# A change to a kernel

A Trainium2 kernel in Tile. Each change is traced through the code before it is run; then its result is given, and at the end why.

## The inputs

From the reference program:

~~~python
D_MODEL = 2048
BATCH = 1
SEQ = 256
DEPTH = 1
HEAD_DIM = 128
RET_HEADS = 8
GDN_HEADS = 8
RET_WIDTH = RET_HEADS * HEAD_DIM
GDN_WIDTH = GDN_HEADS * HEAD_DIM
MIX_WIDTH = RET_WIDTH + GDN_WIDTH
D_FF = 5632
CHUNK = 64
CONV_K = 4
ROPE_THETA = 10000.0
EPS = 1e-6
N_IN = 4 * RET_WIDTH + 4 * GDN_WIDTH + 2 * GDN_HEADS
kernel_name = "hybrid_retention_gdn_macaron"
_drawn_inputs = setup_inputs
def setup_inputs(seed: int = 0) -> dict:
    key = jax.random.key(seed)
    ks = jax.random.split(key, 20)
    f32 = jnp.float32
    def nrm(k, shape, fan_in):
        return jax.random.normal(k, shape, f32) * fan_in ** -0.5
    def gain(k, shape):
        return 1.0 + 0.02 * jax.random.normal(k, shape, f32)
    x = jax.random.normal(ks[0], (BATCH, SEQ, D_MODEL), f32)
    positions = jnp.broadcast_to(jnp.arange(SEQ, dtype=jnp.int32), (BATCH, SEQ))
    dt = jnp.exp(jax.random.uniform(ks[10], (DEPTH, GDN_HEADS), f32, np.log(1e-3), np.log(1e-1)))
    return {
        "x": x,
        "positions": positions,
        "norm_ffn1_w": gain(ks[1], (DEPTH, D_MODEL)),
        "ffn1_w_gate": nrm(ks[2], (DEPTH, D_MODEL, D_FF), D_MODEL),
        "ffn1_w_up": nrm(ks[3], (DEPTH, D_MODEL, D_FF), D_MODEL),
        "ffn1_w_down": nrm(ks[4], (DEPTH, D_FF, D_MODEL), D_FF),
        "norm_mix_w": gain(ks[5], (DEPTH, D_MODEL)),
        "w_in": nrm(ks[6], (DEPTH, D_MODEL, N_IN), D_MODEL),
        "conv_w": nrm(ks[7], (DEPTH, CONV_K, 3 * GDN_WIDTH), CONV_K),
        "gdn_a_log": jnp.log(jax.random.uniform(ks[8], (DEPTH, GDN_HEADS), f32, 1.0, 16.0)),
        "gdn_dt_bias": dt + jnp.log(-jnp.expm1(-dt)),
        "gdn_norm_w": gain(ks[9], (DEPTH, HEAD_DIM)),
        "w_out": nrm(ks[11], (DEPTH, MIX_WIDTH, D_MODEL), MIX_WIDTH),
        "norm_ffn2_w": gain(ks[12], (DEPTH, D_MODEL)),
        "ffn2_w_gate": nrm(ks[13], (DEPTH, D_MODEL, D_FF), D_MODEL),
        "ffn2_w_up": nrm(ks[14], (DEPTH, D_MODEL, D_FF), D_MODEL),
        "ffn2_w_down": nrm(ks[15], (DEPTH, D_FF, D_MODEL), D_FF),
        "norm_final_w": gain(ks[16], (D_MODEL,)),
    }
def setup_inputs(seed=0):
    import zlib
    import numpy as np
    out = dict(_drawn_inputs(seed))
    spreads = {}
    factors = {'norm_ffn1_w': 5.081,
     'norm_mix_w': 2.872,
     'gdn_norm_w': 19.204,
     'norm_ffn2_w': 25.845,
     'norm_final_w': 24.518}
    for name, (base, spread) in spreads.items():
        noise = np.random.default_rng([zlib.crc32(name.encode()), seed]).standard_normal(out[name].shape)
        drawn = base * np.exp(spread * noise) if base else spread * noise
        out[name] = __import__('jax').numpy.asarray(drawn.astype(out[name].dtype))
    for name, factor in factors.items():
        out[name] = (out[name] * factor).astype(out[name].dtype)
    return out
~~~

## The kernel

This version passes the check below. Parts that the changes do not touch are left out, as marked.

~~~python
import math
from collections import deque
from contextlib import ExitStack
from functools import partial
from itertools import islice
import numpy as np
import concourse.bass as bass
import concourse.tile as tile
from concourse import mybir
from concourse._compat import with_exitstack
F32 = mybir.dt.float32
F32R = mybir.dt.float32r
AF = mybir.ActivationFunctionType
ALU = mybir.AluOpType
PSUM = bass.MemoryType.PSUM
P = 128
T = 256
NT = T // P
D = 2048
KD = D // P
FF = 5632
NB = 512
HD = 128
NH = 8
EPS = 1e-6
Q = 32
KEPT = 4
LEAD = 3
PAD = 8
NLEV = 7
HALF = P // 2
LEV0 = 5
B0 = 1 << LEV0
RET_W = NH * HD
O_RQ, O_RK, O_RV, O_RG = 0, RET_W, 2 * RET_W, 3 * RET_W
O_GQ, O_GK, O_GV, O_GZ = (4 * RET_W + i * RET_W for i in range(4))
O_AB = 8 * RET_W
N_IN = 8 * RET_W + 2 * NH
OUT_ORDER = [(4 * i + j, r0 + j) for i, r0 in enumerate((NH, NH + 4, 0, 4)) for j in range(4)]
C_ID = 0
C_U = C_ID + P
C_SL = C_U + P
C_LEV = C_SL + P
C_INVF = C_LEV + (NLEV - LEV0) * HALF
C_DEC = C_INVF + 64
C_END = C_DEC + NH * T
# ... lines 47 to 53 left out
    def level(k):
        b = 1 << k
        return (r // (2 * b) == s // (2 * b)) & (r % (2 * b) >= b) & (s % (2 * b) < b)
# ... lines 57 to 69 left out
def hybrid_layer(ctx: ExitStack, tc: tile.TileContext, a: dict, out: bass.AP):
    nc = tc.nc
    V, S, G, PE = nc.vector, nc.scalar, nc.gpsimd, nc.tensor
    E = mybir.EngineType
    const = ctx.enter_context(tc.tile_pool(name="const", bufs=1))
    keep = ctx.enter_context(tc.tile_pool(name="keep", bufs=1))
    small = ctx.enter_context(tc.tile_pool(name="small", bufs=2))
    wraw = ctx.enter_context(tc.tile_pool(name="wraw", bufs=4))
    wsp = ctx.enter_context(tc.tile_pool(name="wsp", bufs=4))
    acc = ctx.enter_context(tc.tile_pool(name="acc", bufs=4, space=PSUM))
    mx = ctx.enter_context(tc.tile_pool(name="mx", bufs=2, space=PSUM))
    cv = ctx.enter_context(tc.tile_pool(name="cv", bufs=1, space=PSUM))
    qd = ctx.enter_context(tc.tile_pool(name="qd", bufs=1, space=PSUM))
    x = keep.tile([P, NT, D], F32, name="x")
    xv = a["x"][0].rearrange("(t p) d -> p t d", p=P)
    ident = const.tile([P, P], F32, name="ident")
    nwt = const.tile([P, 3, KD], F32, name="nwt")
    xtv = a["xt"][:, 3 * KD:].rearrange("p (k t) -> p k t", t=T)
    cexp = {}
    for e in (-0.5, 0.5):
        t = const.tile([P, 1], F32, name=f"cexp{'n' if e < 0 else 'p'}")
        V.memset(t, e)
        cexp[e] = t
    S.copy(const.tile([P, 1], F32, name="act"), t)
    zero = small.tile([P, NB], F32, name="junk", bufs=1)
    V.memset(zero, 0.0)
    warm = mx.tile([P, NB], F32, name="mx")
    for n in (NB, NB - P):
        PE.matmul(warm[:, :n], lhsT=zero[:, :P], rhs=zero[:, :n], start=True, stop=True)
    xh = keep.tile([P, KD, T], F32R, name="xh")
    xl = keep.tile([P, KD, T], F32R, name="xl")
    def weight_piece(src, k, n, pool=wsp, both=None):
        raw = wraw.tile([P, k, n], F32, name="raw")
        nc.sync.dma_start(raw, src)
        if both is None:
            both = pool.tile([P, k, n], F32R, name="whi"), pool.tile([P, k, n], F32R, name="wlo")
        hi, lo = both
        S.copy(hi, raw)
        V.tensor_tensor(lo, raw, hi.bitcast(F32), ALU.subtract)
        return hi, lo
    def split(hi, lo, src):
        S.copy(hi, src)
        V.tensor_tensor(lo, src, hi.bitcast(F32), ALU.subtract)
    def triple(o, left, k, t, hi, lo, first, last):
        lh, ll = left(k)
        sh = lh[:, t * P:(t + 1) * P]
        sl = ll[:, t * P:(t + 1) * P]
        PE.matmul(o, lhsT=sh, rhs=hi, start=first, stop=False)
        PE.matmul(o, lhsT=sh, rhs=lo, start=False, stop=False)
        PE.matmul(o, lhsT=sl, rhs=hi, start=False, stop=last)
    def product_pieces(rows, w, c0, sizes=()):
        k, sizes = 0, list(sizes)
        while k < len(rows):
            n = sizes.pop(0) if sizes else 2
            r0 = rows[k][1]
            yield range(k, k + n), w[r0 * P:(r0 + n) * P, c0:c0 + NB].rearrange("(k p) f -> p k f", p=P)
            k += n
    class Stream:
        def __init__(self):
            self.plan, self.ready, self.at, self.lead = [], deque(), 0, 0
        def add(self, w, pieces, pool=None):
            self.plan += [(w, src, len(ks), pool) for ks, src in pieces]
        def take(self, w, n):
            while self.at < len(self.plan) and len(self.ready) <= self.lead:
                name, src, k, pool = self.plan[self.at]
                self.ready.append((name, k, weight_piece(src, k, NB, pools[pool] if pool else wsp)))
                self.at += 1
            name, k, parts = self.ready.popleft()
            assert (name, k) == (w, n)
            return parts
    stream, pools = Stream(), {}
    def whole(w, rows, c0, sizes=()):
        stream.add((w.tensor.name, c0), product_pieces(rows, w, c0, sizes))
    def product_units(left, w, rows, c0, sizes=()):
        accs = [acc.tile([P, NB], F32, name="acc") for _ in range(NT)]
        def units():
            for ks, _ in product_pieces(rows, w, c0, sizes):
                hi, lo = stream.take((w.tensor.name, c0), len(ks))
                for j, k in enumerate(ks):
                    for t in range(NT):
                        triple(accs[t], left, rows[k][0], t, hi[:, j, :], lo[:, j, :], k == 0, k == len(rows) - 1)
                        yield
        return accs, units()
    def staggered_product(left, w, rows, c0, kept):
        accs = [acc.tile([P, NB], F32, name="acc") for _ in range(NT)]
        pieces = list(product_pieces(rows, w, c0))
        split_pieces = {}
        def piece(i, t):
            if t == 0:
                split_pieces[i] = stream.take((w.tensor.name, c0), len(pieces[i][0]))
            hi, lo = split_pieces[i]
            for j, k in enumerate(pieces[i][0]):
                triple(accs[t], left, rows[k][0], t, hi[:, j, :], lo[:, j, :], k == 0, k == len(rows) - 1)
        lag = 2
        stream.lead = 1
# ... lines 165 to 175 left out
    def do_later():
        while later:
            later.popleft()()
    def beside(units, every=2):
        for i, _ in enumerate(units):
            if (i + 1) % every == 0 and i > 1 and later:
                later.popleft()()
    def product(*args, every=2):
        accs, units = product_units(*args)
        beside(units, every)
        return accs
    def x_left(k):
        return xh[:, k, :], xl[:, k, :]
    def vector_transposed(dst, src):
        dv = dst.rearrange("p n (t c) -> p t n c", t=NT)
        sv = src.rearrange("p t (n c) -> p t n c", c=P)
        def piece(r):
            for q in range(0, P, Q):
                V.transpose(dv[q:q + Q, :, :, r:r + Q], sv[r:r + Q, :, :, q:q + Q])
        return [partial(piece, r) for r in range(0, P, Q)]
    def square_sum(ssq, b, t):
        junk = small.tile([P, NB], F32, name="junk", bufs=1)
        S.activation(junk, x[:, t, b * NB:(b + 1) * NB], AF.Square, accum_out=ssq[:, t, b:b + 1])
    def norm_tile(i, k, xt, early=False):
        w = nwt[:, i, k:k + 1]
        hi, lo = xh[:, k, :], xl[:, k, :]
        if early:
            V.tensor_scalar_mul(hi, xt, w)
        else:
            S.mul(hi, xt, w)
        V.scalar_tensor_tensor(lo, xt, w, hi.bitcast(F32), ALU.mult, ALU.subtract)
    def norm_pair(i, k):
        pt = mx.tile([P, 2, T], F32, name="mx")
        for j in range(2):
            for t in range(NT):
                PE.transpose(pt[:, j, t * P:(t + 1) * P], x[:, t, (k + j) * P:(k + j + 1) * P], ident)
        for j in range(2):
            norm_tile(i, k + j, pt[:, j, :])
    def norm_block(ssq, i, b, xt=None):
        kb = NB // P
        ks = range(b * kb, (b + 1) * kb)
        def squares():
            for t in range(NT):
                square_sum(ssq, b, t)
        if xt is None:
            return [partial(norm_pair, i, k) for k in ks[::2]] + [squares]
        return (vector_transposed(xt, x[:, :, b * NB:(b + 1) * NB]) + [partial(norm_tile, i, k, xt[:, k - ks[0], :]) for k in ks]
                + [squares])
    def power(dst, src, e, w):
        G.tensor_tensor(dst, src, cexp[e][:, 0:1].broadcast_to([P, w]), ALU.pow)
    def row_factor(ssq):
        w = ssq.shape[1]
        r = small.tile([P, w], F32, name="rms")
        V.tensor_reduce(r, ssq, mybir.AxisListType.X, ALU.add)
        V.tensor_scalar(r, r, 1.0 / D, EPS, ALU.mult, ALU.add)
        q = small.tile([P, w], F32, name="rfac")
        power(q, r, -0.5, w)
        return q
    def ffn(idx, factor, after, lead=None):
# ... lines 235 to 239 left out
        with (tc.manual_schedule(engines={E.PE, E.DVE, E.Activation}), tc.tile_pool(name=f"ffn{idx}", bufs=1) as hp, tc.tile_pool(name=f"ffe{idx}", bufs=1) as ep,
              tc.tile_pool(name=f"wlast{idx}", bufs=KEPT) as wl):
            pools["last"] = wl
            if idx == 1:
                hp.tile([P, PAD], F32, name="pad")
            hh = hp.tile([P, len(halves[0]) * kb, T], F32R, name="hh")
            hl = hp.tile([P, len(halves[0]) * kb, T], F32R, name="hl")
            def h_left(k):
                return hh[:, k, :], hl[:, k, :]
            for hf in halves:
                rows = [(k, k) for k in range(KD)]
                for i, b in enumerate(hf):
# ... lines 252 to 265 left out
                    sg = ep.tile([P, NT, NB], F32, name="sg", bufs=4 - idx)
# ... lines 267 to 269 left out
                    h = ep.tile([P, NT, NB], F32, name="h", bufs=4 - idx)
                    for t in range(NT):
                        V.scalar_tensor_tensor(h[:, t, :], u[t], rf[:, t:t + 1], sg[:, t, :], ALU.mult, ALU.mult)
                    ht = ep.tile([P, kb, T], F32, name="ht")
                    later.extend(vector_transposed(ht, h))
                    for j in range(0, kb, 2):
                        ks = slice(i * kb + j, i * kb + j + 2)
                        later.append(partial(split, hh[:, ks, :], hl[:, ks, :], ht[:, j:j + 2, :]))
                r0 = hf[0] * kb
                rows = [(k, r0 + k) for k in range(len(hf) * kb)]
                last = hf is halves[1]
                for b in range(nout):
                    if last and idx == 2 and b == nout - 1:
                        o = staggered_product(h_left, wd, rows, b * NB, KEPT)
                    else:
                        o = product(h_left, wd, rows, b * NB)
                    for t, ot in enumerate(o):
                        xs = x[:, t, b * NB:(b + 1) * NB]
                        V.scalar_tensor_tensor(xs, ot, 0.5, xs, ALU.mult, ALU.add)
                        if last:
                            after(b, t, ep)
    def rows_of(k0, n):
        return [(k, k0 + k) for k in range(n)]
    def ffn_plan(idx, lead):
        wg, wu, wd = a[f"ffn{idx}_w_gate"][0], a[f"ffn{idx}_w_up"][0], a[f"ffn{idx}_w_down"][0]
        nblk, nout, kb = FF // NB, D // NB, NB // P
        halves = [range(0, (nblk + 1) // 2), range((nblk + 1) // 2, nblk)]
        for hf in halves:
            for b in hf:
                if b == 0 and lead:
                    g = list(product_pieces(rows_of(0, KD), wg, 0, (1, 1)))
                    u = list(product_pieces(rows_of(0, KD), wu, 0))
                    gn, un = (wg.tensor.name, 0), (wu.tensor.name, 0)
                    stream.add(gn, g[:1])
                    g = g[1:]
                    for i in range(len(u)):
                        stream.add(gn, g[i:i + 1])
                        stream.add(un, u[i:i + 1])
                else:
                    whole(wg, rows_of(0, KD), b * NB)
                    whole(wu, rows_of(0, KD), b * NB)
            rows = rows_of(hf[0] * kb, len(hf) * kb)
            for b in range(nout):
                if idx == 2 and hf is halves[1] and b == nout - 1:
                    pieces = list(product_pieces(rows, wd, b * NB))
                    stream.add((wd.tensor.name, b * NB), pieces[:-KEPT])
                    stream.add((wd.tensor.name, b * NB), pieces[-KEPT:], "last")
                else:
                    whole(wd, rows, b * NB)
    def mixer_plan():
        wi, wo = a["w_in"][0], a["w_out"][0]
        half = RET_W // 2
        for c0 in ([O_GK, O_GQ, O_GV, O_GZ, O_RQ] + [o + half for o in (O_GK, O_GQ, O_GV)]
                   + [O_RK, O_GZ + half, O_RV, O_RG] + [o + half for o in (O_RQ, O_RK, O_RV, O_RG)]):
            whole(wi, rows_of(0, KD), c0)
        pair = [list(product_pieces(OUT_ORDER, wo, b * NB)) for b in range(2)]
        first = 3 * len(pair[0]) // 4
        for part in (slice(0, first), slice(first, None)):
            for b in range(2):
                stream.add((wo.tensor.name, b * NB), pair[b][part])
        for b in range(2, D // NB):
            whole(wo, OUT_ORDER, b * NB)
    ffn_plan(1, True)
    mixer_plan()
    ffn_plan(2, False)
    ssqs = [small.tile([P, NT, D // NB], F32, name=f"ssq{i}", bufs=1) for i in range(4)]
    params = ExitStack()
    par = params.enter_context(tc.tile_pool(name="par", bufs=1))
    cst = par.tile([P, C_DEC - P], F32, name="cst")
    alog = par.tile([P, NH], F32, name="alog")
    dtb = par.tile([P, NH], F32, name="dtb")
    gnw = par.tile([P, HD], F32, name="gnw")
    cw = par.tile([P, 24, 4], F32, name="cw")
    posi = par.tile([P, NT], mybir.dt.int32, name="posi")
    def start(k, pool):
        xt = pool.tile([P, 2, T], F32, name="h", bufs=3)
        if k == 0:
            first = pool.tile([P, 3 * KD + T], F32, name="h", bufs=3)
            nc.scalar.dma_start(first, a["xt"][:, :3 * KD + T])
            V.tensor_copy(nwt.rearrange("p i k -> p (i k)"), first[:, :3 * KD])
        n = 2 if k else 1
        (nc.sync if k else nc.scalar).dma_start(xt[:, 2 - n:], xtv[:, k + 2 - n:k + 2, :])
        for j in range(2):
            norm_tile(0, k + j, xt[:, j, :] if k + j else first[:, 3 * KD:], k + j == 0)
        b, r = divmod(k, NB // P)
        if r:
            cs = slice(b * NB, (b + 1) * NB)
            nc.sync.dma_start(x[:, :, cs], xv[:, :, cs])
        elif b:
            for t in range(NT):
# ... lines 360 to 367 left out
    def to_mixer(b, t, pool):
        if t == NT - 1:
            later.extend(norm_block(ssqs[1], 1, b, None if b == D // NB - 1 else pool.tile([P, NB // P, T], F32, name="ht")))
    def first_factor():
        for t in range(NT):
            square_sum(ssqs[0], D // NB - 1, t)
        return row_factor(ssqs[0])
    ffn(1, first_factor, to_mixer, start)
    with tc.manual_schedule(engines={E.PE, E.DVE, E.Activation}), tc.tile_pool(name="gd", bufs=1) as gd:
        gd.tile([P, PAD], F32, name="pad")
        def mixed_out(o, b, xt=None):
            for t in range(NT):
                xs = x[:, t, b * NB:(b + 1) * NB]
                V.tensor_tensor(xs, o[t], xs, ALU.add)
            later.extend(norm_block(ssqs[2], 2, b, xt))
        env = dict(x_left=x_left, ident=ident, mx=mx, cv=cv, qd=qd, product=product, product_units=product_units, power=power,
# ... lines 384 to 388 left out
    with tc.tile_pool(name="nrm2", bufs=1) as nrm:
        nw = nrm.tile([P, D], F32, name="normw")
# ... lines 391 to 411 left out
def mixer(tc, a, gd, env):
    nc = tc.nc
    V, S, G, PE = nc.vector, nc.scalar, nc.gpsimd, nc.tensor
    x_left, ident, mx, cv, qd, power = (env[k] for k in ("x_left", "ident", "mx", "cv", "qd", "power"))
# ... lines 416 to 418 left out
    GH = 4
    NG = NH // GH
    GW = GH * HD
    with ExitStack() as ctx:
        rt = ctx.enter_context(tc.tile_pool(name="rt", bufs=1))
        mk = ctx.enter_context(tc.tile_pool(name="mk", bufs=1))
        sm = ctx.enter_context(tc.tile_pool(name="sm", bufs=1))
        pb = ctx.enter_context(tc.tile_pool(name="pb", bufs=2))
        dr = ctx.enter_context(tc.tile_pool(name="dr", bufs=2, space=bass.MemoryType.DRAM))
        cst, alog, dtb, gnw, cw, posi = env["params"]
        def C(o, n=P):
            return cst[:, o - P:o - P + n]
        U, SL = C(C_U), C(C_SL)
        ones = mk.tile([P, 1], F32, name="ones")
        V.memset(ones, 1.0)
        chains, convs, side = deque(), deque(), deque()
        waits = {id(lane): 0 for lane in (chains, convs, side)}
        def advance():
            for lane in (chains, convs, side):
                waits[id(lane)] -= 1
                while waits[id(lane)] <= 0 and lane:
                    n = next(lane[0], None)
                    if n is None:
                        lane.popleft()
                    else:
                        waits[id(lane)] = n
        def run(units):
            for _ in units:
                advance()
        def until(done):
            while not done():
                advance()
        held = set()
        def hold(name):
            while name in held:
                yield 1
            held.add(name)
        rf, pes, read, PES = [], [], set(), 2
        def evacuated(col, dst=None, func=AF.Copy, free=None):
            ps, units = product_units(x_left, w_in, rows, col)
            run(units)
            if dst is None:
                until(lambda: len(pes) < PES or id(pes[-PES]) in read)
                dst = pb.tile([P, NT, NB], F32, name="pe", bufs=PES)
                pes.append(dst)
            else:
                until(free)
                dst = dst()
            for t in range(NT):
                S.activation(dst[:, t, :], ps[t], func, scale=rf[0][:, t:t + 1])
            return dst
        cosT = mk.tile([P, NT, 64], F32, name="cosT")
        sinT = mk.tile([P, NT, 64], F32, name="sinT")
        g = mk.tile([P, NT, NH], F32, name="g")
        g2 = mk.tile([P, 2, NT, NH], F32R, name="g2")
        slr = mk.tile([P, P], F32R, name="slr")
        S.copy(slr, SL)
        beta = mk.tile([P, NT, NH], F32, name="beta")
        eg = mk.tile([P, NT + 1, NH], F32, name="eg")
        kdl = eg[:, NT, :]
        def gates_chain():
# ... lines 480 to 483 left out
            wab = gd.tile([P, KD, 2, 2 * NH], F32R, name="wab", tag="ml")
            weight_piece(src, KD, 2 * NH, both=(wab[:, :, 0, :], wab[:, :, 1, :]))
            yield 8
            abt = mx.tile([P, 512], F32, name="mx")
# ... lines 488 to 491 left out
            abc = gd.tile([4 * NH, T], F32, name="abc", tag="st")
            S.copy(abc, abt[:4 * NH, :T])
            yield 2
            ab = mx.tile([P, NT, 4 * NH], F32, name="mx")
            ab2 = sm.tile([P, NT, 4 * NH], F32, name="ab2")
# ... lines 497 to 500 left out
            sab = sm.tile([P, NT, 2 * NH], F32, name="sab")
            V.tensor_tensor(sab, ab2[:, :, :2 * NH], ab2[:, :, 2 * NH:], ALU.add)
            z = sm.tile([P, NT, NH], F32, name="z")
            for t in range(NT):
                V.tensor_tensor(z[:, t, :], sab[:, t, :NH], dtb, ALU.add)
            az = sm.tile([P, NT, NH], F32, name="az")
# ... lines 507 to 509 left out
            eb = sm.tile([P, NT, NH], F32, name="eb")
            S.activation(eb, sab[:, :, NH:], AF.Exp, scale=-1.0)
            ea = sm.tile([P, NH], F32, name="ea")
# ... lines 513 to 524 left out
            gp = mx.tile([P, 512], F32, name="mx")
# ... lines 526 to 529 left out
        def rotary_chain():
            posf = sm.tile([P, NT], F32, name="posf")
            V.tensor_copy(posf, posi)
            ang = sm.tile([P, NT, 64], F32, name="ang")
# ... lines 534 to 542 left out
            turns = sm.tile([P, NT, 64], F32, name="turns")
            th = sm.tile([P, NT, 64], F32R, name="th")
            tl = sm.tile([P, NT, 64], F32, name="tl")
            for _ in range(2):
# ... lines 547 to 550 left out
                for part in parts:
                    yield 4
                    for tx in (th.bitcast(F32), tl):
                        V.scalar_tensor_tensor(ang, tx, -part, ang, ALU.mult, ALU.add)
            yield 2
            V.tensor_scalar(ang, ang, -math.pi, math.pi, ALU.max, ALU.min)
# ... lines 557 to 559 left out
            V.scalar_tensor_tensor(ang, ang, -1.0, ang, ALU.mult, ALU.min)
            V.tensor_scalar(ang, ang, math.pi / 2, None, ALU.add)
            yield 2
            S.activation(cosT, ang, AF.Sin)
        def bc(ap, n=P):
            return ap.unsqueeze(2).broadcast_to([P, ap.shape[1], n])
        def conv_chain(src, ct0, dst):
            yield from hold("y")
            y = pb.tile([P, GH, T], F32, name="y", bufs=1)
            for i in range(0, GH, 2):
                pt = cv.tile([P, 2, T], F32, name="cv")
                for j in range(2):
                    for t in range(NT):
                        PE.transpose(pt[:, j, t * P:(t + 1) * P], src[:, t, (i + j) * P:(i + j + 1) * P], ident)
                for j in range(2):
                    S.mul(y[:, i + j, :], pt[:, j, :], cw[:, ct0 + i + j, 3:4])
                if i + 2 == GH:
                    read.add(id(src))
                yield 2
                for j in range(2):
                    w = cw[:, ct0 + i + j, :]
                    yy = y[:, i + j, :]
                    for lag in (1, 2, 3):
                        V.scalar_tensor_tensor(yy[:, lag:], pt[:, j, :T - lag], w[:, 3 - lag:4 - lag], yy[:, lag:],
                                               ALU.mult, ALU.add)
                    yield 3
            S.activation(dst(), y, AF.Silu)
            held.discard("y")
        def tokens(src, c):
            pt = mx.tile([P, GH, P], F32, name="mx")
            for j in range(GH):
                PE.transpose(pt[:, j, :], src[:, j, c * P:(c + 1) * P], ident)
            return pt
        def square_sums(pt, dst):
            junk = sm.tile([P, P], F32, name="junk")
            for j in range(GH):
                S.activation(junk, pt[:, j, :], AF.Square, accum_out=dst[:, j:j + 1])
        def four(f):
            pt = mx.tile([P, GH, P], F32, name="mx")
            for j in range(GH):
                lhsT, rhs = f(j)
                PE.matmul(pt[:, j, :], lhsT=lhsT, rhs=rhs, start=True, stop=True)
            return pt
        def b4(ap):
            return ap.unsqueeze(1).broadcast_to([P, 4, ap.shape[1]])
        gates, mixed = {}, []
        def delta_chain(gi, ins):
            hs = gi * GH
            while "vT" not in ins:
                yield 1
            kq, vT = ins["kq"], ins["vT"]
            kT, qT = kq[:, :, 0, :], kq[:, :, 1, :]
            dec = gd.tile([P, GH, NT, P], F32, name="dec")
            for h0 in range(0, GH, 2):
                gu = [gd.tile([P, 4, P], F32R, name="gu", tag="Pm", bufs=2) for _ in range(2)]
                for i in range(8):
                    h, c = hs + h0 + i % 4 // 2, i % 2
                    V.tensor_scalar_mul(gu[i // 4][:, i % 4, :], U, g2[:, i // 4, c, h:h + 1].bitcast(F32))
                yield 4
                dp = mx.tile([P, 4, P], F32, name="mx")
                for i in range(2):
                    PE.matmul(dp, lhsT=slr, rhs=gu[i], start=i == 0, stop=i == 1)
                dv = dec[:, h0:h0 + 2].rearrange("p h c t -> p (h c) t")
                S.activation(dv, dp, AF.Exp)
                G.tensor_tensor(dv, dv, U.unsqueeze(1).broadcast_to([P, 4, P]), ALU.mult)
            yield 2
            ss = sm.tile([P, 2, NT * GH], F32, name="ss")
            kd = gd.tile([P, GH, P], F32, name="kd")
            for c in range(NT):
                if c:
                    yield 3
                pt = tokens(kT, c)
                square_sums(pt, ss[:, 0, c * GH:(c + 1) * GH])
                if c == 0:
                    V.tensor_tensor(kd, pt, bc(kdl[:, hs:hs + GH]), ALU.mult)
            for c in range(NT):
                yield 3
                square_sums(tokens(qT, c), ss[:, 1, c * GH:(c + 1) * GH])
            yield 3
            V.tensor_scalar(ss, ss, EPS, None, ALU.add)
            nk = sm.tile([P, NT * GH], F32, name="nk")
            power(nk, ss[:, 0, :], 0.5, NT * GH)
            ck = sm.tile([P, NT, GH], F32, name="ck")
            V.reciprocal(ck, ss[:, 0, :].rearrange("p (a b) -> p a b", a=NT))
            V.tensor_tensor(ck, ck, beta[:, :, hs:hs + GH], ALU.mult)
            vh = gd.tile([P, NT, GH, P], F32, name="vh")
            for c in range(NT):
                yield 2
                V.tensor_tensor(vh[:, c], tokens(vT, c), bc(nk[:, c * GH:(c + 1) * GH]), ALU.mult)
            Nt = gd.tile([P, GH, NT, P], F32, name="Nt")
            At = gd.tile([P, GH, NT, P], F32, name="At")
            for j in range(GH):
                yield 3
                pt = mx.tile([P, NT, 2, P], F32, name="mx")
                for c in range(NT):
                    PE.matmul(pt[:, c], lhsT=kT[:, j, c * P:(c + 1) * P], rhs=kq[:, j, :, c * P:(c + 1) * P],
                              start=True, stop=True)
                for c in range(NT):
                    V.scalar_tensor_tensor(Nt[:, j, c, :], pt[:, c, 0, :], ck[:, c, j:j + 1], dec[:, j, c, :],
                                           ALU.mult, ALU.mult)
                V.tensor_tensor(At[:, j], pt[:, :, 1, :], dec[:, j], ALU.mult)
            Ntf = Nt.rearrange("p h c t -> p (h c) t")
            quads = [slice(q, q + 4) for q in range(0, GH * NT, 4)]
            def quad(f, m=P):
                pt = qd.tile([P, 4, HALF], F32, name="qd")
                for i in range(4):
                    yield 1
                    lhsT, rhs = f(i)
                    PE.matmul(pt[:m, i, :], lhsT=lhsT, rhs=rhs, start=True, stop=True)
                return pt[:m]
            NM, BS, RS = GH * NT, P // B0, P // (GH * NT * (P // B0))
            BP = NM * BS
            Nd = gd.tile([P, NM, B0], F32, name="Nd", tag="st")
            for q in range(0, P, B0):
                G.tensor_copy(Nd[q:q + B0], Ntf[q:q + B0, :, q:q + B0])
            nd = dr.tile([NM, P, B0], F32, name="nd")
            nc.gpsimd.dma_start(nd.rearrange("m p c -> p m c"), Nd)
            Ub = gd.tile([P, B0, B0], F32, name="Ub", tag="X")
            Yb = gd.tile([P, B0 // RS, B0], F32, name="Yb")
            G.memset(Yb, 0.0)
            for r in range(RS):
                G.memset(Yb[r * BP:(r + 1) * BP].rearrange("p a c -> p (a c)")[:, r::B0 + RS], 1.0)
            for r in range(RS):
                nc.gpsimd.dma_start(Ub[r * BP:(r + 1) * BP].rearrange("p j c -> p (j c)"),
                                    nd.rearrange("m (b j) c -> (m b) (j c)", j=B0))
            Y = gd.tile([P, NM, P], F32, name="Y")
            G.memset(Y, 0.0)
            yield 28
            for j in range(B0 - 1):
                w, n = B0 - 1 - j, j // RS + 1
                yn = gd.tile([P, 3 * B0], F32, name="yn")
                yv = yn[:, :n * w].rearrange("p (i c) -> p i c", c=w)
                V.tensor_tensor(yv, Ub[:, j:j + 1, j + 1:].broadcast_to([P, n, w]), Yb[:, :n, j:j + 1].broadcast_to([P, n, w]), ALU.mult)
                V.tensor_tensor(Yb[:, :n, j + 1:], Yb[:, :n, j + 1:], yv, ALU.subtract)
                yield 1
            yield 1
            yd = dr.tile([NM, P, B0], F32, name="yd")
            for r in range(RS):
                nc.gpsimd.dma_start(yd.rearrange("m (b a r) c -> r (m b) a c", b=BS, r=RS)[r], Yb[r * BP:(r + 1) * BP])
            Yd = gd.tile([P, NM, B0], F32, name="Yd", tag="st")
            nc.gpsimd.dma_start(Yd, yd.rearrange("m p c -> p m c"))
            yield 32
            for i, q in enumerate(range(0, P, B0)):
                (S.copy, V.tensor_copy)[i % 2](Y[q:q + B0, :, q:q + B0], Yd[q:q + B0])
            yield 2
            X = gd.tile([P, NM, P], F32, name="X")
            for sl in quads:
                V.transpose(X[:, sl].rearrange("p i c -> p (i c)"), Y[:, sl].rearrange("p i c -> p (i c)"))
            for lev in range(LEV0, NLEV):
# ... lines 709 to 713 left out
                for sl, Xl in zip(quads, left):
                    pms.append(gd.tile([P, 4, HALF], F32, name="Pm", bufs=2))
                    d = yield from quad(lambda i: (Ntf[:, sl.start + i, :], Xl[:, i]))
                    V.tensor_tensor(pms[-1], d, msk, ALU.mult)
                if lev < NLEV - 1:
                    for sl, Xl, Pm in zip(quads, left, pms):
                        d = yield from quad(lambda i: (Y[:, sl.start + i, :], Pm[:, i, :]))
                        V.tensor_tensor(Xl, Xl, d.rearrange("p i (n b) -> p i n b", b=b), ALU.subtract)
                    yield 1
                    for sl in quads:
                        for n in range(0, P, 2 * b):
                            top, low = slice(n, n + b), slice(n + b, n + 2 * b)
                            V.transpose(Y[top, sl, low], X[low, sl, top])
                else:
                    for sl, Pm in zip(quads, pms):
                        Yr = Y[:HALF, sl, HALF:]
                        d = yield from quad(lambda i: (Pm[:, i, :], Y[:, sl.start + i, HALF:]), HALF)
                        V.tensor_tensor(Yr, Yr, d, ALU.subtract)
            Yv = Y.rearrange("p (h c) t -> p h c t", c=NT)
            w = gd.tile([P, NT, GH, P], F32, name="w", tag="X")
            o = gd.tile([P, NT, GH, P], F32, name="o", tag="Nt")
            st = gd.tile([P, GH, P], F32, name="st")
# ... lines 736 to 742 left out
            ks = gd.tile([P, GH, P], F32, name="ks", tag="Pm", bufs=2)
# ... lines 744 to 752 left out
            sq = gd.tile([P, NT * GH, P], F32, name="sq", tag="Y")
            S.activation(sq, of, AF.Square)
            yield 3
            so = sm.tile([P, NT * GH], F32, name="so")
            V.tensor_reduce(so, sq, mybir.AxisListType.X, ALU.add)
            V.tensor_scalar(so, so, 1.0 / HD, None, ALU.mult)
            V.scalar_tensor_tensor(so, ss[:, 1, :], EPS * HD, so, ALU.mult, ALU.add)
            fac = sm.tile([P, NT * GH], F32, name="fac")
            power(fac, so, -0.5, NT * GH)
            yield 7
            zs = gates[gi]
            for c in range(NT):
                for j in range(GH):
                    i = c * GH + j
                    mj = zs[:, c, j * HD:(j + 1) * HD]
                    V.scalar_tensor_tensor(mj, of[:, i, :], fac[:, i:i + 1], mj, ALU.mult, ALU.mult)
        def delta_gate(gi):
            gates[gi] = zs = evacuated(O_GZ + gi * GW, partial(mk.tile, [P, NT, NB], F32, name="gate"), AF.Silu,
                                       lambda: gi == 0 or id(gates[0]) in read)
            for c in range(NT):
                zv = zs[:, c, :].rearrange("p (h e) -> p h e", h=GH)
                G.tensor_tensor(zv, zv, gnw.unsqueeze(1).broadcast_to([P, GH, HD]), ALU.mult)
        def delta_products(gi, ins):
            hs, cs = gi * GH, gi * GW
            def kq(part):
                if part == 0:
                    ins["kq"] = gd.tile([P, GH, 2, T], F32, name="kq", bufs=2)
                return ins["kq"][:, :, part, :]
            def vT():
                ins["vT"] = gd.tile([P, GH, T], F32, name="vT", tag="ml")
                return ins["vT"]
            convs.append(conv_chain(evacuated(O_GK + cs), 8 + hs, partial(kq, 0)))
            convs.append(conv_chain(evacuated(O_GQ + cs), hs, partial(kq, 1)))
            convs.append(conv_chain(evacuated(O_GV + cs), 16 + hs, vT))
        def mixed_chain(r0, src, tags):
            if isinstance(src, list):
                while len(src) < 2:
                    yield 1
                src = src[0]
            if len(tags) == 1:
                both = gd.tile([P, 2, GH, T], F32R, name=f"m{r0}", tag=tags[0], bufs=2)
                parts = both[:, 0], both[:, 1]
            else:
                parts = [gd.tile([P, GH, T], F32R, name=f"m{n}{r0}", tag=tag) for n, tag in zip("hl", tags)]
            mixed.append((r0, *parts))
            for i in range(0, GH, 2):
                yield 4
                pt = mx.tile([P, 2, T], F32, name="mx")
                for j in range(2):
                    for t in range(NT):
                        PE.transpose(pt[:, j, t * P:(t + 1) * P], src[:, t, (i + j) * P:(i + j + 1) * P], ident)
                split(parts[0][:, i:i + 2], parts[1][:, i:i + 2], pt)
            read.add(id(src))
        def rotated_chain(src, dst):
            yield from hold("y")
            r = pb.tile([P, NT, GH, 2, 64], F32, name="y", bufs=1)
            t2 = pb.tile([P, NT, GH, 2, 64], F32, name="sq", bufs=1)
            sv = src.rearrange("p t (h a d) -> p t h a d", h=GH, a=2)
            for t in range(NT):
                cb = cosT[:, t, :].unsqueeze(1).unsqueeze(1).broadcast_to([P, GH, 2, 64])
                sb = sinT[:, t, :].unsqueeze(1).broadcast_to([P, GH, 64])
                G.tensor_tensor(t2[:, t, :, 0, :], sv[:, t, :, 1, :], sb, ALU.mult)
                G.tensor_tensor(t2[:, t, :, 1, :], sv[:, t, :, 0, :], sb, ALU.mult)
                V.tensor_tensor(r[:, t], sv[:, t], cb, ALU.mult)
            read.add(id(src))
            yield 8
            for t in range(NT):
                V.tensor_tensor(r[:, t, :, 0, :], r[:, t, :, 0, :], t2[:, t, :, 0, :], ALU.subtract)
                V.tensor_tensor(r[:, t, :, 1, :], r[:, t, :, 1, :], t2[:, t, :, 1, :], ALU.add)
            yield 6
            rv = r.rearrange("p t h a d -> p t h (a d)")
            for i in range(0, GH, 2):
                pt = mx.tile([P, 2, T], F32, name="mx")
                for j in range(2):
                    for t in range(NT):
                        PE.transpose(pt[:, j, t * P:(t + 1) * P], rv[:, t, i + j, :], ident)
                S.copy(dst[:, i:i + 2, :], pt)
                if i + 2 == GH:
                    held.discard("y")
                yield 2
        def retention_chain(hs, qT, kT, v, gate):
            rd = rt.tile([P, GH, T], F32, name="rd")
            nc.sync.dma_start(rd.rearrange("p h t -> p (h t)"), a["cst"][:, C_DEC + hs * T:C_DEC + (hs + GH) * T])
            yield 4
            scs = []
            for j in range(GH):
                yield 2
                sc = rt.tile([P, 384], F32, name="sc", bufs=4)
                pt = mx.tile([P, 512], F32, name="mx")
                PE.matmul(pt[:, 0:T], lhsT=kT[:, j, 0:P], rhs=qT[:, j, :], start=True, stop=True)
                PE.matmul(pt[:, T:T + P], lhsT=kT[:, j, P:], rhs=qT[:, j, P:], start=True, stop=True)
                V.tensor_tensor(sc[:, :T], pt[:, :T], rd[:, j, :], ALU.mult)
                V.tensor_tensor(sc[:, T:], pt[:, T:T + P], rd[:, j, :P], ALU.mult)
                scs.append(sc)
            yield 5
            op = [mx.tile([P, GH, P], F32, name="mx") for _ in range(NT)]
            o = rt.tile([P, NT, GH, P], F32, name="rd")
            for j in range(GH):
                vj = slice(j * HD, (j + 1) * HD)
                PE.matmul(op[0][:, j, :], lhsT=scs[j][:, 0:P], rhs=v[:, 0, vj], start=True, stop=True)
            for j in range(GH):
                vj = slice(j * HD, (j + 1) * HD)
                PE.matmul(op[1][:, j, :], lhsT=scs[j][:, P:T], rhs=v[:, 0, vj], start=True, stop=False)
                PE.matmul(op[1][:, j, :], lhsT=scs[j][:, T:], rhs=v[:, 1, vj], start=False, stop=True)
            for t in range(NT):
                S.copy(o[:, t], op[t])
            done.append(hs)
            yield 3
            mv = sm.tile([P, NT * GH, 2], F32, name="mv")
            for t in range(NT):
                yield 3
                for j in range(GH):
                    bs = sm.tile([P, 6], F32, name="bs", bufs=4)
                    V.bn_stats(bs, o[:, t, j, :])
                    V.bn_aggr(mv[:, t * GH + j, :], bs)
            ve = sm.tile([P, NT * GH], F32, name="ve")
            V.tensor_scalar(ve, mv[:, :, 1], EPS, None, ALU.add)
            rs = sm.tile([P, NT * GH], F32, name="rs")
            power(rs, ve, -0.5, NT * GH)
            yield 5
            for t in range(NT):
                yield 2
                for j in range(GH):
                    i = t * GH + j
                    V.tensor_scalar(o[:, t, j, :], o[:, t, j, :], mv[:, i, 0:1], rs[:, i:i + 1],
                                    ALU.subtract, ALU.mult)
            yield 2
            while not gate:
                yield 2
            mg = gate[0]
            for t in range(NT):
                V.tensor_tensor(mg[:, t, :], o[:, t].rearrange("p h e -> p (h e)"), mg[:, t, :], ALU.mult)
            gate.append(None)
        def rotated(col, name):
            src = evacuated(col)
            dst = rt.tile([P, GH, T], F32, name=name)
            side.append(rotated_chain(src, dst))
            return dst
        def retention_products(gi, qT, between=None):
            hs, cs = gi * GH, gi * GW
            kT = rotated(O_RK + cs, "rkT")
            if between:
                between()
            v = evacuated(O_RV + cs, partial(rt.tile, [P, NT, NB], F32, name="rv"), free=lambda: len(done) == gi)
            gate = []
            side.append(retention_chain(hs, qT, kT, v, gate))
            gate.append(evacuated(O_RG + cs, None, AF.Silu))
            return gate
        done = []
        ins = [{}, {}]
        side.append(rotary_chain())
        chains.append(gates_chain())
        chains.append(delta_chain(0, ins[0]))
        delta_products(0, ins[0])
        delta_gate(0)
        chains.append(mixed_chain(NH, gates[0], ["kq"]))
        q0 = rotated(O_RQ, "rqT")
        delta_products(1, ins[1])
        chains.append(delta_chain(1, ins[1]))
        r0 = retention_products(0, q0, lambda: delta_gate(1))
        chains.append(mixed_chain(NH + GH, gates[1], ["X", "Y"]))
        chains.append(mixed_chain(0, r0, ["At", "Nt"]))
        r1 = retention_products(1, rotated(O_RQ + GW, "rqT"))
        chains.append(mixed_chain(GH, r1, ["vh", "ml"]))
        def m_left(k):
            return tuple(p[:, k % 4, :] for p in mixed[k // 4][1:])
        pair = [product_units(m_left, a["w_out"][0], OUT_ORDER, b * NB) for b in range(2)]
        for _, units in pair:
            run(islice(units, 3 * GH * NT))
        until(lambda: not chains and not convs and not side)
        for b, (o, units) in enumerate(pair):
            env["beside"](units, 3)
            env["mixed_out"](o, b, pb.tile([P, NB // P, T], F32, name="y" if b else "sq", bufs=1))
        for b in range(2, D // NB):
            o = product(m_left, a["w_out"][0], OUT_ORDER, b * NB, every=3)
            last = b == D // NB - 1
            env["mixed_out"](o, b, None if last else pb.tile([P, NB // P, T], F32, name="y", bufs=1))
_INS = ["x", "positions", "norm_ffn1_w", "ffn1_w_gate", "ffn1_w_up", "ffn1_w_down", "norm_mix_w", "w_in", "conv_w",
        "gdn_a_log", "gdn_dt_bias", "gdn_norm_w", "w_out", "norm_ffn2_w", "ffn2_w_gate", "ffn2_w_up", "ffn2_w_down",
        "norm_final_w"]
def kernel(**inputs):
    import concourse.bacc as _bacc
    from concourse.bass_utils import run_bass_kernel_spmd as _run
    nc = _bacc.Bacc("TRN2", target_bir_lowering=False, num_devices=1)
    host = {n: np.ascontiguousarray(inputs[n]) for n in _INS}
    norms = [host.pop(n)[0] for n in ("norm_ffn1_w", "norm_mix_w", "norm_ffn2_w")]
# ... lines 939 to 944 left out
    for name, v in host.items():
        arrays[f"in_{name}_dram"] = v
        args[name] = nc.dram_tensor(f"in_{name}_dram", v.shape, mybir.dt.from_np(v.dtype), kind="ExternalInput").ap()
    out = nc.dram_tensor("out_0_dram", (1, T, D), F32, kind="ExternalOutput").ap()
# ... lines 949 to 953 left out
~~~

## The check

Each version is built for the chip and then run in the instruction-level simulator with its race detector on. The run must end, and the outputs must be finite and agree with the reference within bounds. A version can fail by a data race, a semaphore race, a deadlock, NaN or inf, wrong values, a read of memory that it has not written, or a refusal by the build. The simulator fills memory that was never written with NaN and refuses most reads of bytes that still belong to an earlier tile. Tile gives a tile its slot at its first write; tiles of one tag take their slots in the order in which the code first writes them, while other ready work may be reordered; a deadlock over slots is found when the kernel is built.

## Change 1, to the kernel above

~~~diff
--- before.py
+++ after.py
@@ -323,10 +323,10 @@
                    + [O_RK, O_GZ + half, O_RV, O_RG] + [o + half for o in (O_RQ, O_RK, O_RV, O_RG)]):
             whole(wi, rows_of(0, KD), c0)
         pair = [list(product_pieces(OUT_ORDER, wo, b * NB)) for b in range(2)]
-        first = 3 * len(pair[0]) // 4
-        for part in (slice(0, first), slice(first, None)):
+        n = len(pair[0]) // 4
+        for i in range(0, len(pair[0]), n):
             for b in range(2):
-                stream.add((wo.tensor.name, b * NB), pair[b][part])
+                stream.add((wo.tensor.name, b * NB), pair[b][i:i + n])
         for b in range(2, D // NB):
             whole(wo, OUT_ORDER, b * NB)
     ffn_plan(1, True)
@@ -602,7 +602,7 @@
             return pt
         def b4(ap):
             return ap.unsqueeze(1).broadcast_to([P, 4, ap.shape[1]])
-        gates, mixed = {}, []
+        gates, mixed, made = {}, [], []
         def delta_chain(gi, ins):
             hs = gi * GH
             while "vT" not in ins:
@@ -675,7 +675,7 @@
             nd = dr.tile([NM, P, B0], F32, name="nd")
             nc.gpsimd.dma_start(nd.rearrange("m p c -> p m c"), Nd)
             Ub = gd.tile([P, B0, B0], F32, name="Ub", tag="X")
-            Yb = gd.tile([P, B0 // RS, B0], F32, name="Yb")
+            Yb = gd.tile([P, B0 // RS, B0], F32, name="Yb", tag="Pm", bufs=2)
             G.memset(Yb, 0.0)
             for r in range(RS):
                 G.memset(Yb[r * BP:(r + 1) * BP].rearrange("p a c -> p (a c)")[:, r::B0 + RS], 1.0)
@@ -803,6 +803,7 @@
                         PE.transpose(pt[:, j, t * P:(t + 1) * P], src[:, t, (i + j) * P:(i + j + 1) * P], ident)
                 split(parts[0][:, i:i + 2], parts[1][:, i:i + 2], pt)
             read.add(id(src))
+            made.append(r0)
         def rotated_chain(src, dst):
             yield from hold("y")
             r = pb.tile([P, NT, GH, 2, 64], F32, name="y", bufs=1)
@@ -833,30 +834,27 @@
         def retention_chain(hs, qT, kT, v, gate):
             rd = rt.tile([P, GH, T], F32, name="rd")
             nc.sync.dma_start(rd.rearrange("p h t -> p (h t)"), a["cst"][:, C_DEC + hs * T:C_DEC + (hs + GH) * T])
+            o = v.rearrange("p t (h e) -> p t h e", h=GH)
             yield 4
-            scs = []
-            for j in range(GH):
-                yield 2
-                sc = rt.tile([P, 384], F32, name="sc", bufs=4)
-                pt = mx.tile([P, 512], F32, name="mx")
-                PE.matmul(pt[:, 0:T], lhsT=kT[:, j, 0:P], rhs=qT[:, j, :], start=True, stop=True)
-                PE.matmul(pt[:, T:T + P], lhsT=kT[:, j, P:], rhs=qT[:, j, P:], start=True, stop=True)
-                V.tensor_tensor(sc[:, :T], pt[:, :T], rd[:, j, :], ALU.mult)
-                V.tensor_tensor(sc[:, T:], pt[:, T:T + P], rd[:, j, :P], ALU.mult)
-                scs.append(sc)
-            yield 5
-            op = [mx.tile([P, GH, P], F32, name="mx") for _ in range(NT)]
-            o = rt.tile([P, NT, GH, P], F32, name="rd")
-            for j in range(GH):
-                vj = slice(j * HD, (j + 1) * HD)
-                PE.matmul(op[0][:, j, :], lhsT=scs[j][:, 0:P], rhs=v[:, 0, vj], start=True, stop=True)
-            for j in range(GH):
-                vj = slice(j * HD, (j + 1) * HD)
-                PE.matmul(op[1][:, j, :], lhsT=scs[j][:, P:T], rhs=v[:, 0, vj], start=True, stop=False)
-                PE.matmul(op[1][:, j, :], lhsT=scs[j][:, T:], rhs=v[:, 1, vj], start=False, stop=True)
-            for t in range(NT):
-                S.copy(o[:, t], op[t])
-            done.append(hs)
+            for j0 in range(0, GH, 2):
+                scs = []
+                for j in range(j0, j0 + 2):
+                    yield 2
+                    sc = rt.tile([P, 384], F32, name="sc", bufs=2)
+                    pt = mx.tile([P, 512], F32, name="mx")
+                    PE.matmul(pt[:, 0:T], lhsT=kT[:, j, 0:P], rhs=qT[:, j, :], start=True, stop=True)
+                    PE.matmul(pt[:, T:T + P], lhsT=kT[:, j, P:], rhs=qT[:, j, P:], start=True, stop=True)
+                    V.tensor_tensor(sc[:, :T], pt[:, :T], rd[:, j, :], ALU.mult)
+                    V.tensor_tensor(sc[:, T:], pt[:, T:T + P], rd[:, j, :P], ALU.mult)
+                    scs.append(sc)
+                yield 3
+                op = mx.tile([P, NT, 2, P], F32, name="mx")
+                for j, sc in zip(range(j0, j0 + 2), scs):
+                    vj = slice(j * HD, (j + 1) * HD)
+                    PE.matmul(op[:, 0, j - j0, :], lhsT=sc[:, 0:P], rhs=v[:, 0, vj], start=True, stop=True)
+                    PE.matmul(op[:, 1, j - j0, :], lhsT=sc[:, P:T], rhs=v[:, 0, vj], start=True, stop=False)
+                    PE.matmul(op[:, 1, j - j0, :], lhsT=sc[:, T:], rhs=v[:, 1, vj], start=False, stop=True)
+                S.copy(o[:, :, j0:j0 + 2], op)
             yield 3
             mv = sm.tile([P, NT * GH, 2], F32, name="mv")
             for t in range(NT):
@@ -883,6 +881,7 @@
             for t in range(NT):
                 V.tensor_tensor(mg[:, t, :], o[:, t].rearrange("p h e -> p (h e)"), mg[:, t, :], ALU.mult)
             gate.append(None)
+            done.append(hs)
         def rotated(col, name):
             src = evacuated(col)
             dst = rt.tile([P, GH, T], F32, name=name)
@@ -896,7 +895,8 @@
             v = evacuated(O_RV + cs, partial(rt.tile, [P, NT, NB], F32, name="rv"), free=lambda: len(done) == gi)
             gate = []
             side.append(retention_chain(hs, qT, kT, v, gate))
-            gate.append(evacuated(O_RG + cs, None, AF.Silu))
+            dst = None if gi else partial(rt.tile, [P, NT, NB], F32, name="rg")
+            gate.append(evacuated(O_RG + cs, dst, AF.Silu, lambda: True))
             return gate
         done = []
         ins = [{}, {}]
@@ -917,12 +917,15 @@
         def m_left(k):
             return tuple(p[:, k % 4, :] for p in mixed[k // 4][1:])
         pair = [product_units(m_left, a["w_out"][0], OUT_ORDER, b * NB) for b in range(2)]
-        for _, units in pair:
-            run(islice(units, 3 * GH * NT))
-        until(lambda: not chains and not convs and not side)
-        for b, (o, units) in enumerate(pair):
-            env["beside"](units, 3)
-            env["mixed_out"](o, b, pb.tile([P, NB // P, T], F32, name="y" if b else "sq", bufs=1))
+        for i in range(4):
+            until(lambda: len(made) > i)
+            for b, (o, units) in enumerate(pair):
+                part = islice(units, GH * NT)
+                if i < 3:
+                    run(part)
+                    continue
+                env["beside"](part, 3)
+                env["mixed_out"](o, b, pb.tile([P, NB // P, T], F32, name="y" if b else "sq", bufs=1))
         for b in range(2, D // NB):
             o = product(m_left, a["w_out"][0], OUT_ORDER, b * NB, every=3)
             last = b == D // NB - 1
~~~

### Trace

1. The hunks in order.
 - `mixer_plan`: the w_out stream order for output blocks 0 and 1 changes from 6+6+2+2 pieces to four rounds of `n` pieces each.
 - `gates, mixed, made`: a new Python list.
 - `Yb`: moves from its own slot in `gd` to tag `"Pm"`, bufs 2.
 - `mixed_chain`: appends to `made` at its end.
 - `retention_chain`: `o` becomes a view of `v` (tag `rv`), `sc` goes from 4 to 2 slots, `op` becomes one `mx` bank per two heads, and tag `rd` loses its second user.
 - `done.append(hs)` moves to the end of that chain.
 - `retention_products`: the gate of `gi == 0` goes to a new `rt` tile `rg`; `gi == 1` still uses `pe`.
 - The tail: four rounds of `until(len(made) > i)`, with 8 units of each product per round.

2. Stream order. `OUT_ORDER` has 16 rows and pieces hold 2 rows, so `len(pair[0])` is 8 and `n` is 2. The plan is b0 pieces 0-1, b1 pieces 0-1, b0 2-3, b1 2-3, and so on up to 6-7. One piece yields 2 rows × NT 2 = 4 times, and `islice(units, GH * NT)` takes 8, so exactly two pieces. Does `islice` pull a ninth unit and so take a third piece early? It stops after its count without another `next`, so `stream.take` for the following piece runs in the next round. `take` prepares pieces in the plan's order and hands out the oldest. The assertion `(name, k) == (w, n)` holds in all four rounds. Round 3 ends with k = 15 for t = 0 and 1. Each triple is emitted before its yield, so the final `last=True` matmul is issued even though the generator is never resumed.

3. Does a round read parts that are not yet made? Rows 4i..4i+3 use `mixed[i]`. The `chains` deque is first in, first out, with mixed chains NH, NH+4, 0, 4, so both `mixed` and `made` fill in that order, matching `OUT_ORDER`. `made.append(r0)` follows both `split` calls, so round i reads only emitted writes. The lambda over `i` is evaluated inside its own iteration.

4. Can an `until` never end? Round 1 needs `delta_chain(1)`, which waits for `"vT" in ins`, supplied by the `convs` lane. Round 2 needs `r0` to have length 2, which retention chain 0 gives. Round 3 needs `r1` to have length 2, which retention chain 1 gives after `gate[0]` was appended by `evacuated`. Every `advance` moves all three lanes.
 The removed `until(not chains and not convs and not side)` guarded the `sq` and `y` tiles taken next. After `made` reaches 4, `r1` has its None, so the last entry in `side` has ended, and all rotated chains precede it in that lane. The convolutions ended because `delta_chain(1)` consumed their outputs. The old guard is implied.

5. The four `acc` tiles. The pair allocates 4 with bufs 4, and the `RG` evacuation of gi = 1 was emitted before. The first writes are b0 t0, t1, then b1 t0, t1. Each group has its own bank, so the interleaving starts no second group in a bank. No lane uses `acc`. Nothing is pending on it across the waits.

6. `Yb` under tag `Pm`. NM = 8, BS = 4, RS = 4, so `Yb` is 8 × 32 fp32 = 1 KiB. `gu` is 2 KiB, so the slot size is unchanged. The order of first writes in one delta chain is gu0..gu3, Yb, two Pm (level 5), two Pm (level 6), ks. With slots a and b: gu a, b, a, b; Yb a; Pm b, Pm a. `Yb` waits for gu2, whose reader is the PE matmul `dp`, emitted earlier. The second level-5 Pm waits for the DMA into `yd`, which is emitted before `Yd` is loaded; `Y` and the level-5 inputs depend on that load already. Is `Yb` still needed while both `pms` are live? Its last use is that DMA, so no. `G.memset(Yb, 0.0)` covers the whole tile before the strided ones are set and before the vector loop reads it. In chain 1 the first gu follows ks of chain 0, whose uses lie in left-out lines, but the chain is sequential.

7. `o` aliasing `v`. For j0 = 0, PE reads `v[:, 0, 0:256]` and `v[:, 1, 0:256]`, then `S.copy(o[:, :, 0:2], op)` writes columns 0:256 of both t. For j0 = 2, PE reads 256:512, which is untouched. Does head 1 read anything that head 0 overwrote? The copy follows both heads' matmuls, and its dependence through `op` covers all six of them. After the second copy all of `v` is output. The shapes agree: [P, 2, 2, 128] on each side. ScalarE may read PSUM and write SBUF.

8. `op` is 2 × 2 × 128 fp32 = 2 KiB, one bank. The sequence per head is (0,j) start/stop, (1,j) start, (1,j) accumulate. The Trainium skill's PSUM page says a first matmul clears the written-bits of its whole bank in the quadrants it writes, without clearing data. Could head 1's start break head 0's group? Head 0's accumulating matmul is already issued and PE writes land in issue order; between a start and its accumulation there is no other start in this bank. The values stand.

9. `sc` with two slots. Trip j0 = 0 fills both; at j0 = 2 the third `sc` waits for the `op` matmuls of head 0, emitted before it. The `scs` list is rebuilt per trip, so no old handle is read. Of `mx`, `pt` and `op` are each consumed without a yield inside, so a neighbouring chain cannot be caught between their write and read. The former code held two `mx` tiles at once here; now only one is held.

10. `rv` reuse. `v` of gi = 1 is first written after `until(len(done) == 1)`. Since `o` now lives in `rv` until `V.tensor_tensor(mg..., o...)`, the move of `done.append` behind that line is needed, and it is present. Does this wait close a loop? Chain 0 needs only `gate[0]`, appended in `retention_products(0)` before `RQ1` starts. It stands in `side` ahead of both gi = 1 rotated chains, so nothing from gi = 1 is needed first. `rqT` and `rkT` are rewritten only by chains behind it.

11. `rd` now has one user per chain. The DMA for gi = 1 is emitted after chain 0 has ended, so its readers precede it and the sync queue has no forward wait.

12. `rg` and the `pe` list. `rg` is first written by `S.activation` for both t. It is read by the product with `o` and then by `mixed_chain(0, ...)`, whose `read.add` on it is harmless. `pes` is now K0, Q0, V0, RQ0, K1, Q1, V1, RK0, RQ1, RK1, RG1. RQ1 waits for V1, RK1 for RK0, RG1 for RQ1. RQ1 is read in `side` behind chain 0, which ended before RV1 was evacuated. All are met. RG0 no longer waits for V1, but RQ1 does.

13. Space. `rt` gains 4096 bytes for `rg` and loses 2 × 1536 = 3072 for `sc`; `gd` loses 1024 for `Yb`. The net is 4096 − 3072 − 1024 = 0 bytes while both pools are open. `rd` keeps 4096, since [P, 4, 256] equals the removed `o`.

14. The last round. `beside(part, 3)` runs over 8 units as before, and `mixed_out(o, 0, ...)` runs after b0's last matmul. The `norm_block` writes to `xh` come after every w_in product, `RG1` being the last. Partly left out: `gates_chain`; the diff does not alter it, and the printed order up to `RV0` is the same apart from the `Yb` slot.

15. Weighing. No fault was found. The riskiest new access is the copy into `v` in place, with `rv` then reused by gi = 1. The first is closed by the per-head columns and `S.copy(o[:, :, j0:j0 + 2], op)` after its matmuls, the second by `done.append(hs)` behind the last read. What remains is slot timing in interleavings that depend on left-out lines. The forecast is that the version passes.

Verdict before the run: it passes the check (chance of passing: 90 in 100).

### Result

The version passed the check. It also gave the right result on a Trainium2 chip.

## Why change 1 passed

A near version read memory that it had not written, or went out of bounds:

~~~text
RuntimeError: Attempt to read data for sbuf tensor mh12_9216 (id: 1507) accessed memory that's potentially conflicting with
  - w_8958 (line 733, id: 1465)
~~~

From that version to this one:

~~~diff
--- before.py
+++ after.py
@@ -324,8 +324,8 @@
             whole(wi, rows_of(0, KD), c0)
         pair = [list(product_pieces(OUT_ORDER, wo, b * NB)) for b in range(2)]
-        first = 3 * len(pair[0]) // 4
-        for part in (slice(0, first), slice(first, None)):
+        n = len(pair[0]) // 4
+        for i in range(0, len(pair[0]), n):
             for b in range(2):
-                stream.add((wo.tensor.name, b * NB), pair[b][part])
+                stream.add((wo.tensor.name, b * NB), pair[b][i:i + n])
         for b in range(2, D // NB):
             whole(wo, OUT_ORDER, b * NB)
@@ -603,5 +603,5 @@
         def b4(ap):
             return ap.unsqueeze(1).broadcast_to([P, 4, ap.shape[1]])
-        gates, mixed = {}, []
+        gates, mixed, made = {}, [], []
         def delta_chain(gi, ins):
             hs = gi * GH
@@ -804,4 +804,5 @@
                 split(parts[0][:, i:i + 2], parts[1][:, i:i + 2], pt)
             read.add(id(src))
+            made.append(r0)
         def rotated_chain(src, dst):
             yield from hold("y")
@@ -917,10 +918,13 @@
             return tuple(p[:, k % 4, :] for p in mixed[k // 4][1:])
         pair = [product_units(m_left, a["w_out"][0], OUT_ORDER, b * NB) for b in range(2)]
-        for _, units in pair:
-            run(islice(units, 3 * GH * NT))
-        until(lambda: not chains and not convs and not side)
-        for b, (o, units) in enumerate(pair):
-            env["beside"](units, 3)
-            env["mixed_out"](o, b, pb.tile([P, NB // P, T], F32, name="y" if b else "sq", bufs=1))
+        for i in range(4):
+            until(lambda: len(made) > i)
+            for b, (o, units) in enumerate(pair):
+                part = islice(units, GH * NT)
+                if i < 3:
+                    run(part)
+                    continue
+                env["beside"](part, 3)
+                env["mixed_out"](o, b, pb.tile([P, NB // P, T], F32, name="y" if b else "sq", bufs=1))
         for b in range(2, D // NB):
             o = product(m_left, a["w_out"][0], OUT_ORDER, b * NB, every=3)
~~~

The easiest break is in the tail. `mixed_chain` runs `mixed.append((r0, *parts))`, then yields 4 before each `split`, so a tile in `mixed` may be unwritten. `m_left(k)` takes `mixed[k // 4]`, so rows 4 to 7 read the tiles of `NH + GH` = 12, `mh12` among them, in tag `"X"`.

The near version kept `run(islice(units, 3 * GH * NT))`: 24 units of block 0 in a row, with no test that the split had been emitted. Its message names a read of `mh12_9216` against `w_8958`, and `w` is the earlier tile of tag `"X"`. The read therefore met bytes still held by `w`. The reader is likely a w_out matmul, since the message names no instruction.

In this version `until(lambda: len(made) > i)` precedes round i, and `made.append(r0)` follows both `split` calls. Each round takes 8 units, exactly 4 rows, and `mixer_plan` streams two pieces per block per round to match.

The kernel before had the same `run` lines, but a wait further up guarded them. `RG0` was then in `pes`, two places before `RK1`, so `evacuated` for `RK1` waited until `id` of `RG0` was in `read`. Only the end of `mixed_chain(0, r0, ...)` adds it, and that chain stands behind those of `NH` and `NH + GH` in `chains`. The first three entries of `mixed`, all that 24 units read, were therefore split before the tail. With `rg`, `RG0` is no longer in `pes` and `RK1` waits only for `RK0`, so the near version has lost that guard. The deciding rule, that a tile must be written before it is read, comes from the stated check and the message.

The trace in hindsight. The forecast was right. Step 3 decided it, closing the fault the near version shows by `made.append(r0)` after both `split` calls. Step 2's count holds: 8 units are 4 rows, two pieces. Step 12 gives the new `pe` waits correctly, but leaves out that `RK1` used to wait for `RG0`, and so for the first three mixed chains; it calls the `read.add` harmless without saying that it had been the tail's guard.

Step 5 is false in "Nothing is pending on it across the waits": four open sums, two per block, stay in `acc` across the waits of rounds 1 to 3. They survive because each is in a bank of its own, and its tile keeps its slot until its last use; no printed lane allocates from `acc`, so none has to wait for one.

Step 15 named the in-place copy into `v` as the riskiest access; the near version's run points to the read of `mixed`. The pass settles, for the simulator and for one correct chip run, the doubts on `rv` reuse, the `Yb` slot and the order of the stream. Steps 6 and 14 touched left-out lines and said so.

To carry over. When a tile is put in a list before its chain writes it, and a change removes a wait or alters how many `advance()` calls come before the reader, check that the reader waits on a mark set after the last write, not on the list entry or on lane timing.
